# A change to a kernel

A Trainium2 kernel in raw Bass. Each change is traced through the code before it is run; then its result is given, and at the end why.

## The inputs

From the reference program:

~~~python
D_MODEL = 1024
BATCH = 1
SEQ = 256
DEPTH = 2
HEAD_DIM = 64
MIX_HALF = D_MODEL // 2
SGU_GROUPS = 4
SGU_WIDTH = MIX_HALF
SGU_GROUP_DIM = SGU_WIDTH // SGU_GROUPS
CHUNK = 128
DIFF_HEADS = MIX_HALF // (2 * HEAD_DIM)
DIFF_QK = DIFF_HEADS * 2 * HEAD_DIM
DIFF_V = DIFF_HEADS * 2 * HEAD_DIM
Q_BLOCK = 128
DIL_PAIRS = ((128, 1), (512, 4), (2048, 16))
DIL_GROUPS = len(DIL_PAIRS)
DIL_HEADS = MIX_HALF // HEAD_DIM
DIL_WIDTH = DIL_HEADS * HEAD_DIM
WIN_BLOCK = 128
CONV_WIDTH = MIX_HALF
CONV_K = 31
EVEN_IN = 2 * SGU_WIDTH + 2 * DIFF_QK + DIFF_V
ODD_IN = 2 * DIL_GROUPS * DIL_WIDTH + DIL_WIDTH + 2 * CONV_WIDTH
MIX_OUT = SGU_WIDTH + DIFF_V
N_EVEN = (DEPTH + 1) // 2
N_ODD = DEPTH // 2
N_EXPERTS = 16
N_EXPERT_GROUPS = 4
EXPERTS_PER_GROUP = N_EXPERTS // N_EXPERT_GROUPS
TOP_K = 2
EXPERT_FF = D_MODEL // 2
RMS_EPS = 1e-6
LN_EPS = 1e-5
kernel_name = 'hybrid_sgu_diffattn_dilated_conformer_moe'
~~~

The reference program's inputs, by name, type and shape:

~~~text
x: float32 [1, 256, 1024]
c: float32 [1, 1024]
norm1_g: float32 [2, 1024]
norm2_g: float32 [2, 1024]
ada_w: float32 [2, 1024, 6144]
ada_b: float32 [2, 6144]
ev_w_in: float32 [1, 1024, 2560]
ev_w_out: float32 [1, 1024, 1024]
sgu_ln_g: float32 [1, 512]
sgu_ln_b: float32 [1, 512]
sgu_w: float32 [1, 4, 128, 128]
sgu_b: float32 [1, 4, 128]
lam_q1: float32 [1, 64]
lam_k1: float32 [1, 64]
lam_q2: float32 [1, 64]
lam_k2: float32 [1, 64]
diff_subln_g: float32 [1, 128]
od_w_in: float32 [1, 1024, 4608]
od_w_out: float32 [1, 1024, 1024]
conv_w: float32 [1, 31, 512]
conv_b: float32 [1, 512]
conv_ln_g: float32 [1, 512]
conv_ln_b: float32 [1, 512]
router_w: float32 [1024, 16]
router_b: float32 [16]
moe_w_gu: float32 [2, 16, 1024, 1024]
moe_w_down: float32 [2, 16, 512, 1024]
final_g: float32 [1024]
~~~

## The kernel

This version passes the check below. Parts that the changes do not touch are left out, as marked.

~~~python
from contextlib import ExitStack
import concourse.bass as bass
from concourse import mybir
ALU = mybir.AluOpType
ACT = mybir.ActivationFunctionType
AX = mybir.AxisListType.X
F32 = mybir.dt.float32
F32R = mybir.dt.float32r
I32 = mybir.dt.int32
P = 128
D = 1024
KC = D // P
T = 2
# ... lines 14 to 16 left out
W = 512
# ... lines 18 to 33 left out
BLOCK = [(0,), (1,), (2,), (3, 4), (5,), (5,), (6, 7)] + [(k,) for k in range(8, 14)] + [(14, 15)]
# ... lines 35 to 37 left out
BLOCKS = len(BLOCK)
def columns(b):
    return [POS] if b == SECOND else list(BLOCK[b])
def body_items(ada):
    out = [("A", a) for a in (range(4) if ada else (10, 11))]
    out += [("X", 0), ("X", 1), ("D", 0), ("X", 2), ("D", 1), ("Y", 2), ("D", 2)]
    for b in range(NATURAL, BLOCKS + 1):
        if b < BLOCKS and b != SECOND:
# ... lines 46 to 48 left out
        if b < BLOCKS and b != SECOND:
# ... lines 50 to 65 left out
def y_uses():
    out = [("H", g, n) for g, n, k in FIRST_ROWS if k == 2]
    for b in range(BLOCKS):
# ... lines 69 to 71 left out
    return out + [("D", BLOCKS - 1)]
def t_uses():
    out = [("H", g, n) for g, n, k in FIRST_ROWS if k == 3]
    for b in range(BLOCKS):
# ... lines 76 to 78 left out
        if b % 2 == 1 or b == BLOCKS - 1:
            out.append(("PT", b // 2))
    return out + [("T", BLOCKS - 1)]
# ... lines 82 to 102 left out
        self.before = at // PANELS
# ... lines 104 to 132 left out
def trunk(nc, x, cols, rows, router_b, ada_w, ev_w_in, ev_w_out, sgu_w, od_w_in, od_w_out, w_gu, w_down,
          final_g, out):
    ctx = ExitStack()
    with ctx:
# ... lines 137 to 140 left out
        ring = sb("ring", [P, PANELS, KC * W])
        xs = sb("xs", [P, T, D])
        xh = sb("xh", [P, T, D])
# ... lines 144 to 152 left out
        flag = sb("flag", [P, 2], I32)
# ... lines 154 to 161 left out
        bank = [ctx.enter_context(nc.psum_tensor(f"bank{b}", [P, 512], F32)) for b in range(8)]
        mixT = xh[:, :, :].rearrange("p t (a n) -> p (t a) n", n=2 * P)
# ... lines 164 to 181 left out
        ssq, rms_t, rstd = sm(8, 2), sm(10, 2), sm(12, 2)
        shift = lambda l, s, c: mod[:, l, 24 * s + c:24 * s + c + 1]
        scale = lambda l, s, c: mod[:, l, 24 * s + 8 + c:24 * s + 9 + c]
# ... lines 185 to 231 left out
        acc_even = [gb[:, 1, 0:W], gb[:, 1, W:2 * W]]
        acc_odd = [gb[:, 0, 0:W], gb[:, 0, W:2 * W]]
        acc_experts = acc_odd + [gb[:, 1, W:2 * W], view(512, W)]
# ... lines 235 to 244 left out
        x_hi, x_lo = sb("x_hi", [P, T, D], F32R), sb("x_lo", [P, T, D], F32R)
# ... lines 246 to 251 left out
        front = [[view(o, KC * P) for o in (1024, 4096, 5120, 6144)],
                 [xh[:, 0, :], xh[:, 1, :], gb[:, 0, :], view(3072, KC * P)]]
# ... lines 254 to 263 left out
        router_sum = view(0, 2 * P)
# ... lines 265 to 280 left out
        router_part, router_out, pick_step = (sem(n) for n in ("router_part", "router_out", "pick_step"))
        quarter, xh_dve = sem("quarter"), sem("xh_dve")
# ... lines 283 to 285 left out
        x_ready, ssq_ready, pow_done, xh_ready, xT_ready = (sem(n) for n in (
            "x_ready", "ssq_ready", "pow_done", "xh_ready", "xT_ready"))
        hT_dve, hT_act = sem("hT_dve"), sem("hT_act")
# ... lines 289 to 300 left out
        lgm_ready, pr_ready, oh_ready, flag_ready = (sem(n) for n in ("lgm_ready", "pr_ready", "oh_ready", "flag_ready"))
# ... lines 302 to 308 left out
        hi_ready, lo_ready = sem("hi_ready"), sem("lo_ready")
# ... lines 310 to 315 left out
        ada_v = [ada_w[l].rearrange("(c p) (s j m) -> s j p c m", p=P, s=3, m=W) for l in range(2)]
# ... lines 317 to 323 left out
        def built(l, j):
            return (BLOCKS // 2) * l + j + 1
        def mapped(l, g):
            return len(GROUPS) * l + g + 1
        def nth(l, b):
            return BLOCKS * l + b + 1
# ... lines 330 to 343 left out
        def _(sp):
# ... lines 345 to 348 left out
            def load_pre(l):
                offs = dict(EV_ORDER if l == 0 else OD_ORDER)
                for k, (kind, n) in enumerate(PRE[l]):
# ... lines 352 to 354 left out
                    elif kind == "in":
                        src = (ev_v if l == 0 else od_v)[:, :, offs[n]:offs[n] + W]
                    else:
                        src = out_v[l][:, :, n * W:(n + 1) * W]
# ... lines 359 to 368 left out
            def load_body(l):
                e = {k: k for k in range(NATURAL)}
                for at, (kind, k) in enumerate(BODY[l]):
# ... lines 372 to 374 left out
                    if (kind, k) == ("X", NATURAL):
                        sp.wait_ge(lo_ready, 2 * (l + 1))
# ... lines 377 to 382 left out
                    if k not in e:
                        if k == NATURAL:
                            sp.wait_ge(order_ready, l + 1)
                        e[k] = sp.value_load(order[0:1, k:k + 1], min_val=0, max_val=POS - 1)
# ... lines 387 to 403 left out
            def overflow(l):
                sp.wait_ge(flag_ready, l + 1)
                over = sp.value_load(flag[0:1, l:l + 1])
                with sp.If(over > 0):
                    end = BODY_AT[l] + len(BODY[l])
                    for at in range(end - PANELS, end):
                        sp.wait_ge(panel_done[at % PANELS], at // PANELS + 1)
                    with sp.Fori(0, POS) as e:
                        sp.wait_ge(ov_pe[l], e * 20 + 1)
                        sp.dma_start(rows4(0), gu_v[l][0, e]).then_inc(ov_in[l], 16)
                        sp.dma_start(rows4(1), gu_v[l][1, e]).then_inc(ov_in[l], 16)
                        sp.dma_start(rows4(2), dn_v[l][e]).then_inc(ov_in[l], 16)
                    sp.wait_ge(ov_pe[l], 20 * POS)
            sp.dma_start(col[:, :], cols).then_inc(cols_in, 16)
            for l in range(2):
                load_pre(l)
                load_body(l)
                overflow(l)
        @block.gpsimd
        def _(pool):
# ... lines 424 to 455 left out
            roots = [(rstd, rms_t), (mv[:, 2:3], mv[:, 3:4]), (mv[:, 2:3], mv[:, 3:4]),
                     (ms4[:, 4:8], ms4[:, 0:4]), (ms4[:, 4:8], ms4[:, 0:4]), (rstd, rms_t), (rstd, rms_t),
                     (mv[:, 2:4], mv[:, 0:2]), (rstd, rms_t), (rstd, rms_t)]
            def root(n):
                to, of = roots[n]
                pool.wait_ge(pow_asked, n + 1)
                pool.tensor_tensor(to, of, minus_half.to_broadcast([P, of.shape[1]]), ALU.pow).then_inc(pow_done, 1)
            root(0)
            pool.wait_ge(sguw_in, 16)
            pool.affine_select(out=sgw, in_=sgw, compare_op=ALU.is_ge, fill=0.0, base=0,
                               pattern=[[0, 4], [-1, P]], channel_multiplier=1).then_inc(sguw_masked, 1)
            for n in range(1, 5):
                root(n)
            pool.iota(slot_no.rearrange("p (a b) -> p a b", a=2), [[0, 2], [1, SLOTS]], base=1, channel_multiplier=0,
                      allow_small_or_imprecise_dtypes=True).then_inc(slots_ready, 1)
            for at, n, base in ((0, 2, 0), (2, 1, SORTED - 1), (3, 2, 2), (5, 6, 6), (11, 2, 4)):
                pool.iota(target[:, at:at + n], [[1, n]], base=base, channel_multiplier=0,
                          allow_small_or_imprecise_dtypes=True).then_inc(slots_ready, 1)
            pool.tensor_tensor(router_pick, ident[:, 0:16], ident[:, 32:48], ALU.add).then_inc(pick_step, 1)
            pool.wait_ge(pick_step, 1)
# ... lines 476 to 490 stand in the diff
        @block.tensor
        def _(pe):
            turn, misc = Turn(), Turn()
            def take(which):
                sems = turn_free if which is turn else misc_free
                if which.n:
                    pe.wait_ge(sems, which.value())
            def give(which, ins):
                ins.then_inc(turn_full if which is turn else misc_full, 1)
                which.tick()
            def transposes(blocks, which=None, rows_=P):
                which = which or turn
                b = bank[6] if which is turn else bank[7]
                take(which)
                for k, src in enumerate(blocks):
                    ins = pe.transpose(b[:, k * P:(k + 1) * P], src, ident[:, :])
                give(which, ins)
            def norm_T(ph):
# ... lines 509 to 523 stand in the diff
                    ins.then_inc(xT_ready, 1)
                if ph == 1:
                    next_row(3)
                if ph == 3:
                    keep_busy(1, bank[6])
                if ph % 2 == 1:
                    pe.wait_ge(hT_dve, 4 * (ph + 1))
                    pe.wait_ge(hT_act, 4 * (ph + 1))
            def keep_busy(n, b=bank[5]):
                for _ in range(n):
                    pe.matmul(b[:, :], ident[:, :], ident[:, :].unsqueeze(1).to_broadcast([P, 4, P]),
                              start=True, stop=True)
            def ada_sum(acc, pl):
                take(misc)
                pe.wait_ge(panel_done[pl.slot], pl.done)
                ins = column_sums(bank[7], 0, acc, ones[:, 0:1])
                give(misc, ins)
            def column_sums(b, at, acc, one):
                for m in range(4):
                    for g in range(0, P, 32):
                        ins = pe.matmul(b[g:g + 32, at + m:at + m + 1], acc[:, m * P + g:m * P + g + 32], one,
# ... lines 545 to 588 left out
                                        ident[:, :], start=True, stop=True)
                    give(misc, ins)
            def fill(l, f, part=None):
                p = f // 2
                kind, name, _ = FILLS[l][f]
                pl = pre_place(l, (kind, name))
                banks = [fill_bank(2 * p, l), fill_bank(2 * p + 1, l)]
                tokens = kind == "out" or name in ("v", "u", "vd")
                if f % 2 == 0 and f >= 4 and part != 1:
                    pe.wait_ge(*emptied(l, f - 4))
                    pe.wait_ge(*emptied(l, f - 3))
                conv_first = l == 1 and kind == "out"
                if conv_first and name == 0 and f % 2 == 0:
                    pe.wait_ge(dout_ready, 4)
                first, last = (4, 3) if conv_first else (0, KC - 1)
                half = 1 - f % 2 if conv_first else f % 2
                x_part, w = (mixT if kind == "out" else hT), panel(pl.slot)
                if f % 2 == 0:
                    pe.wait_ge(panel_in[pl.slot], pl.landed)
                first_c = 4 * half + (2 if part == 1 else 0)
# ... lines 609 to 618 stand in the diff
                                            start=(c == first), stop=(c == last), skip_group_check=True)
                        else:
                            for m in range(2):
                                ins = pe.matmul(banks[h][:, m * 256:(m + 1) * 256],
                                                w[:, c, (2 * h + m) * P:(2 * h + m + 1) * P], x_part[:, c, :],
                                                start=(c == 0 and m == 0), stop=(c == KC - 1), skip_group_check=True)
                if f % 2 == 1 and part != 0:
                    ins.then_inc(panel_done[pl.slot], 1)
            def attention(l, g, between):
                base = 6 * (g if l == 0 else g + 1)
                q, k = qT[g % 2], kT[g % 2]
                s_, p_ = (sc, pT) if l == 0 else (sc_o, pT_o)
                todo = list(between)
                for step in ATT_PE[l]:
                    if step == "F":
                        if todo:
                            for f in todo.pop(0):
                                f()
                        continue
                    j = int(step[1])
# ... lines 639 to 785 left out
            def route(l):
# ... lines 787 to 790 left out
                ins.then_inc(router_part, 1)
# ... lines 792 to 794 left out
                pe.wait_ge(router_out, l + 1)
                for t in range(T):
                    ins = pe.matmul(bank[7][:, t * 16:(t + 1) * 16], router_sum[:, t * P:(t + 1) * P], router_pick,
# ... lines 798 to 801 left out
                keep_busy(9 - l, bank[0])
# ... lines 803 to 809 left out
                if l == 0:
                    keep_busy(1, bank[0])
# ... lines 812 to 814 left out
            def gather(b, ccs, slots, w):
                for c, cc in enumerate(ccs):
                    for t in range(T):
                        for x_part in (x_hi, x_lo):
                            ins = pe.matmul(b[:, c * w:(c + 1) * w], x_part[:, t, cc * P:(cc + 1) * P],
                                            slots[:, t, 0:w], start=(t == 0 and x_part is x_hi),
                                            stop=(t == T - 1 and x_part is x_lo))
# ... lines 822 to 840 left out
            def down(b, aT, ws, ccs=range(4)):
                r, done = SLOTS // len(ws), []
                for cc in ccs:
                    for m in range(2):
                        for i, w in enumerate(ws):
                            o, a = 64 * m + r * i, 64 * (cc // 2) + r * i
                            ins = pe.matmul(b[o:o + r, :], aT[:, cc % 2, a:a + r], w[:, cc, W * m:W * m + W],
# ... lines 848 to 860 left out
            def experts(l):
# ... lines 862 to 907 left out
                def result(b):
# ... lines 909 to 911 left out
                    if b == BLOCKS - 1:
                        pe.wait_ge(half_in, 32 * (l + 1))
                        down(to, actT[b % 2], ws, range(2))
                        ccs = range(2, 4)
                    for pl in places:
                        pe.wait_ge(panel_in[pl.slot], pl.landed)
                    done = down(to, actT[b % 2], ws, ccs)
                    for ins, pl in zip(done, places):
                        ins.then_inc(first_done if b == FIRST else panel_done[pl.slot], 1)
                def scatter(b):
                    if l == 0 and b == 0:
                        pe.wait_ge(rows_added, 1)
                    pe.wait_ge(y_free, y_at(l, "D", b))
                    if b % 2 == 0:
                        pe.wait_ge(t_free, t_at(l, "PT", b // 2))
                    for t in range(T):
                        for m in range(2):
                            ins = scatter_part(pt[b // 2 % 2], b % 2, ysb[b % 2], t, m, b == 0, b == BLOCKS - 1)
                            if b == BLOCKS - 1:
                                ins.then_inc(tail_full, 1)
                pe.wait_ge(lo_ready, 2 * (l + 1))
# ... lines 933 to 938 stand in the diff
                    if b >= 2:
                        scatter(b - 2)
                    if b >= 1:
                        rows_of(b)
                        result(b - 1)
                    if b % 2 == 1 or b == BLOCKS - 1:
                        pe.wait_ge(pg_built, built(l, b // 2))
                        slots_T(fill_t("PT", b // 2), pg[b // 2 % 2], range(2 if b % 2 else 1)).then_inc(t_full, 1)
                    up(b, 1)
                    if b == 0:
                        rows_of(b)
                turn_act(BLOCKS - 1)
# ... lines 951 to 959 stand in the diff
                        d = e * 28
                        for q in range(4):
                            pe.wait_ge(ov_dve[l], d + (7 * q + 2))
                            slots_T(bank[3], pg[0], range(1))
                            gather(bank[2], range(KC), pcur[0], SLOTS).then_inc(ov_pe[l], 1)
                            pe.wait_ge(ov_dve[l], d + (7 * q + 3))
                            pe.wait_ge(ov_in[l], e * 48 + 48)
                            gate_up(bank[0], hg[0][:, 0:4, 0:SLOTS], [chunk_of(0)], True, False)
                            gate_up(bank[0], hg[0][:, 4:8, 0:SLOTS], [chunk_of(1)], False, True)[0].then_inc(ov_pe[l], 1)
                            pe.wait_ge(ov_dve[l], d + (7 * q + 4))
                            act_T(bank[3], act_t[0]).then_inc(ov_pe[l], 1)
                            pe.wait_ge(ov_dve[l], d + (7 * q + 5))
                            down(bank[2], actT[0], [rows4(2)])[0].then_inc(ov_pe[l], 1)
                            pe.wait_ge(ov_dve[l], d + (7 * q + 6))
                            for t in range(T):
                                for m in range(2):
                                    ins = scatter_part(pt[0], 0, ysb[0], t, m, True, True)
                            ins.then_inc(ov_pe[l], 1)
                    pe.wait_ge(ov_dve[l], 28 * POS)
            pe.wait_ge(consts, 2)
            norm_T(0)
            pe.wait_ge(cact_ready, 1)
            pe.wait_ge(part_ready, 1)
            for n in (0, 1):
                ada_row(n)
                keep_busy(1)
                ada_row_sum(n)
            keep_busy(1)
# ... lines 988 to 1001 stand in the diff
            def turn_copy(dst, n):
                act.wait_ge(turn_full, turn.value(1))
                turn.tick()
                act.activation(dst, n, ACT.Copy).then_inc(turn_free, 1)
            def square(ph, k):
                t, j = (k % 2, k // 2) if ph % 2 else (k // 2, k % 2)
                to = view(2048 + W * k, W) if ph % 2 else xh[:, t, j * W:(j + 1) * W]
                return act.activation(to, xs[:, t, j * W:(j + 1) * W], ACT.Square, accum_out=ssq4[:, t, j:j + 1])
            def squares(ph):
                if ph == 0:
                    act.wait_ge(x_in, 16)
                for k in range(4):
                    if ph % 2:
                        act.wait_ge(quarter, 4 * (ph // 2) + k + 1)
                    elif ph:
                        act.wait_ge(tail_free, 4 * (ph // 2 - 1) + k + 1)
                    ins = square(ph, k)
                ins.then_inc(ssq_ready, 1)
            def high_part(t):
# ... lines 1021 to 1040 stand in the diff
                t, hs, nh, nk = att_fill(l, j)
                act.wait_ge(score_out, n + 1)
                for v, h in enumerate(heads_of(hs)):
                    slope = 2.0 ** (-2 * (h // 2 + 1)) if l == 0 else 2.0 ** -(h + 1)
                    o = s_[n % 2][:, v * nk:(v + 1) * nk]
                    ins = act.activation(o, o, ACT.Exp, scale=slope, bias=nm[:, h:h + 1], accum_out=den[:, h:h + 1])
                ins.then_inc(p_ready, 1)
            def attention(l, g, between):
                base = 6 * (g if l == 0 else g + 1)
                s_, p_ = (sc, pT) if l == 0 else (sc_o, pT_o)
                todo = list(between)
                for step in ATT_ACT[l]:
                    j = int(step[1]) if len(step) > 1 else 0
                    n, t = base + j, att_fill(l, j)[0]
                    if step == "F":
                        if todo:
                            for f in todo.pop(0):
                                f()
                    elif step[0] == "S":
                        if l == 0:
                            exps(l, n, j, s_, nm_ev[:, t, :], den_ev[:, t, :])
# ... lines 1062 to 1066 left out
            def even():
# ... lines 1068 to 1070 left out
                for h in range(2):
                    wait_fill(act, 0, 2 + h)
                    for m in range(2):
                        c = 2 * h + m
                        for k in range(2):
                            r = slice(64 * k, 64 * k + 64)
                            ins = act.activation(qz[k][r, c, :], fill_bank(2 + h, 0)[r, m * 256:(m + 1) * 256], ACT.Copy,
                                                 scale=0.125 * 4.0 ** (c + 1))
# ... lines 1079 to 1081 left out
                for h in range(2):
                    wait_fill(act, 0, 4 + h)
                    act.activation(kT[0][:, 2 * h:2 * h + 2, :], fill_bank(4 + h, 0)[:, :].rearrange("p (c n) -> p c n", c=2),
                                   ACT.Copy).then_inc(fill_act[0], 1)
                def values_out():
                    for h in range(2):
                        wait_fill(act, 0, 6 + h)
                        act.activation(vv[:, h, :], fill_bank(6 + h, 0)[:, :], ACT.Copy).then_inc(fill_act[0], 1)
                def late_row_out(j):
                    pl = pre_place(0, ("ada", j))
                    act.wait_ge(panel_done[pl.slot], pl.done)
                    act.activation(acc_of(j), bank[j % 2][:, :], ACT.Copy).then_inc(late_out, 1)
# ... lines 1094 to 1104 left out
            def empty_odd(f):
# ... lines 1106 to 1110 left out
                elif name == "v":
                    ins = act.activation(vv[:, h, :], b[:, :], ACT.Copy)
                elif name[0] == "q":
                    for m in range(2):
                        c = 2 * h + m
                        ins = act.activation(qT[int(name[1]) % 2][:, c, :], b[:, m * 256:(m + 1) * 256], ACT.Copy,
                                             scale=qscale[:, c:c + 1])
                else:
                    ins = act.activation(kT[int(name[1]) % 2][:, 2 * h:2 * h + 2, :],
                                         b[:, :].rearrange("p (c n) -> p c n", c=2), ACT.Copy)
                ins.then_inc(fill_act[1], 1)
            def odd():
# ... lines 1123 to 1127 left out
                attention(1, 0, [[], [E(10), E(11)], [], [E(12), E(13)]])
                act.wait_ge(xc_ready, 1)
                act.activation(sg, conv, ACT.Square).then_inc(sq_ready, 1)
                def conv_out():
                    act.wait_ge(xn_ready, 1)
                    for c in range(4):
                        act.activation(mixT[:, 4 + c, :], conv[:, c, :], ACT.Silu, scale=col[:, C_CLG + c:C_CLG + c + 1],
                                       bias=col[:, C_CLB + c:C_CLB + c + 1]).then_inc(dout_ready, 1)
                attention(1, 1, [[], [E(14), E(15)], [conv_out], [E(16), E(17)]])
                def group_exp():
                    act.wait_ge(ediff_ready, 1)
                    act.activation(e_od, e_od, ACT.Exp).then_inc(e_ready, 1)
                attention(1, 2, [[], [], [group_exp]])
                for t in range(T):
                    mixed_T(0, t)
            def row_out(n):
                l, a = ROUTE_ROWS[n]
                pl = body_place(l, ("A", a))
                act.wait_ge(panel_done[pl.slot], pl.done)
                act.activation(acc_experts[n % 4], ROW_BANK[n][:, :], ACT.Copy).then_inc(acc_out, 1)
# ... lines 1148 to 1154 stand in the diff
                    w = width(g)
                    for c, cc in enumerate(chunks(g, n)):
                        ins = act.activation(hg_of[g][:, cc, 0:w], bank[k][:, c * w:(c + 1) * w], ACT.Identity,
                                             scale=scale(l, 1, cc), bias=shift(l, 1, cc))
                    ins.then_inc(y_free if k == 2 else t_free, 1)
                def turn_out(kind, n, dst, w):
                    act.wait_ge(t_full, t_at(l, kind, n))
                    act.activation(dst.rearrange("p a b -> p (a b)")[:, 0:w], bank[3][:, 0:w], ACT.Copy).then_inc(t_free, 1)
                def rows_of(b):
                    for g, n, k in ROWS_AT.get(b, []):
                        if n % 2 == 0:
                            rows_in_place(g, n, k)
                rows_in_place(0, 0, 2)
                for b in range(BLOCKS):
                    if b >= 1:
                        turn_out("T", b - 1, actT[(b - 1) % 2], 256)
                        rows_of(b)
                    if b % 2 == 1 or b == BLOCKS - 1:
                        turn_out("PT", b // 2, pt[b // 2 % 2], 512 if b % 2 else 256)
                    if b >= 2:
                        act.wait_ge(act_ready, nth(l, b - 2))
                    if b == FIRST:
                        act.wait_ge(first_done, 2 * l + 1)
                    elif b < 2:
                        act.wait_ge(front_done, 2 * l + b + 1)
                    else:
                        for k in BLOCK[b]:
                            pl = body_place(l, ("Y", k))
                            act.wait_ge(panel_done[pl.slot], pl.done)
                    act.activation(sil[b % 2], bank[b % 2][:, 0:256], ACT.Silu).then_inc(sil_ready, 1)
                    if b == 0:
                        rows_of(b)
                turn_out("T", BLOCKS - 1, actT[(BLOCKS - 1) % 2], 256)
            def overflow(l):
                act.wait_ge(flag_ready, l + 1)
                over = act.value_load(flag[0:1, l:l + 1])
                with act.If(over > 0):
                    with act.Fori(0, POS) as e:
                        for q in range(4):
                            act.wait_ge(ov_pe[l], e * 20 + (5 * q + 2))
                            act.activation(sil[0], bank[0][:, 0:256], ACT.Silu).then_inc(ov_act[l], 1)
                    act.wait_ge(ov_dve[l], 28 * POS)
                    for k in range(4):
                        ins = square(2 * l + 2, k)
                    ins.then_inc(ov_act[l], 1)
            act.dma_start(xs[:, :, :], x.rearrange("(t p) d -> p t d", p=P)).then_inc(x_in, 16)
# ... lines 1201 to 1204 left out
            for l in range(2):
# ... lines 1206 to 1210 left out
                row_out(4 * l)
                row_out(4 * l + 1)
                norm(2 * l + 1)
                route(l)
                experts(l)
                squares(2 * l + 2)
                overflow(l)
            for t in range(T):
                act.wait_ge(final_ready, t + 1)
                act.dma_start(out[t * P:(t + 1) * P, :], xh[:, t, :]).then_inc(out_sem, 16)
            act.wait_ge(out_sem, 32)
        @block.vector
        def _(dve):
# ... lines 1224 to 1253 left out
            def gate_row2_out(l):
                misc_in()
                dve.tensor_copy(gb[:, 1, 0:W], bank[7 - 2 * l][:, :]).then_inc(misc_free, 1)
            def gates_out(s, halves=(0, 1)):
                for h in halves:
                    misc_in()
                    dve.tensor_copy(gb[:, s, h * W:(h + 1) * W], bank[7][:, :]).then_inc(misc_free, 1)
# ... lines 1261 to 1266 left out
            def scale_up(l, s, cs):
                o = C_NG + 8 * (2 * l + s)
                dve.wait_ge(misc_free, misc.n)
                m = mod[:, l, 24 * s + 8 + cs[0]:24 * s + 9 + cs[-1]]
                return dve.scalar_tensor_tensor(out=m, in0=m, scalar=1.0, in1=col[:, o + cs[0]:o + cs[-1] + 1],
                                                op0=ALU.add, op1=ALU.mult)
            def open_phase(ph):
                scale_up(ph // 2, ph % 2, range(8)).then_inc(x_ready, 1)
            def distances():
                rem, away = oo[:, 0:256].bitcast(I32), oo[:, 256:512]
                for k, d in ((2, 4), (3, 16)):
                    step(dve.tensor_single_scalar(rem, idx, d - 1, ALU.bitwise_and))
                    step(dve.tensor_copy(away, rem))
                    step(dve.tensor_scalar(away, away, 1.0, BIG, ALU.min, ALU.mult))
                    dve.scalar_tensor_tensor(out=dist[:, k, :], in0=dist[:, 0, :], scalar=1.0 / d, in1=away,
                                             op0=ALU.mult, op1=ALU.add).then_inc(dist_done, 1)
                    dve.wait_ge(dist_done, k - 1)
            def rstd_of(ph):
                dve.wait_ge(ssq_ready, ph + 1)
                step(dve.tensor_tensor(ssq, ssq4[:, :, 0], ssq4[:, :, 1], ALU.add))
# ... lines 1287 to 1296 stand in the diff
                                      ALU.mult, ALU.add).then_inc(hT_dve, 1)
            def norm(ph):
                l, s = ph // 2, ph % 2
                if ph:
                    rstd_of(ph)
                tile_1(ph)
# ... lines 1303 to 1310 stand in the diff
                if n >= 2 and (l == 0 or n >= 8):
                    dve.wait_ge(turn_full, at_turn_of(l, n - 2))
                o = s_[n % 2].rearrange("p (h k) -> p h k", h=nh)
                if l == 0:
                    for m in range(2):
                        b = bank[4 + m][:, 2 * P * (n % 2):2 * P * (n % 2) + 2 * P].rearrange("p (h k) -> p h k", h=nh // 2)
                        ins = dve.tensor_tensor(s_[n % 2].rearrange("p (h m k) -> p h m k", m=2, k=nk)[:, :, m, :], b,
                                                dist[:, d:d + 1, 2 * P - nk:2 * P].to_broadcast([P, nh // 2, nk]), ALU.subtract)
                    step(ins)
                else:
                    step(dve.tensor_tensor(o, bank[4 + n % 2][:, :].rearrange("p (h k) -> p h k", h=nh),
                                           dist[:, d:d + 1, 2 * P - nk:2 * P].to_broadcast([P, nh, nk]), ALU.subtract))
                m = mx[:, t, hs]
                step(dve.tensor_reduce(m, o, AX, ALU.max))
                dve.tensor_tensor(nm[:, hs], m, nslope[:, l, hs], ALU.mult).then_inc(score_out, 1)
            def at_turn_of(l, n):
                if l == 0:
                    return 1 + n + 1
                return 1 + 6 + 4 + (n - 6) + 1
            def combine(n, j):
# ... lines 1331 to 1358 left out
            def residual(l, f, k):
# ... lines 1360 to 1363 left out
                dve.tensor_tensor(tmp, fill_bank(f + k, l)[:, :], gb[:, 0, j * W:(j + 1) * W], ALU.mult).then_inc(sem_, 1)
                dve.wait_ge(sem_, n)
                xx = xs[:, t, j * W:(j + 1) * W]
                dve.tensor_tensor(xx, xx, tmp, ALU.add).then_inc(quarter, 1)
                dve.wait_ge(quarter, 4 * l + k + 1)
            def even():
# ... lines 1370 to 1375 left out
                for t in range(T):
# ... lines 1377 to 1381 left out
                    step(dve.tensor_scalar(vn[:, t, :], vg[:, t, :], mv[:, 0:1], mv[:, 2:3], ALU.subtract, ALU.mult))
# ... lines 1383 to 1386 left out
                step(dve.tensor_tensor(lam_t[:, 0:1], lam_t[:, 3:4], lam_t[:, 2:3], ALU.subtract))
# ... lines 1388 to 1431 left out
            def odd():
# ... lines 1433 to 1517 left out
                def group_weights():
                    step(dve.tensor_tensor(nmin, nm_od[:, 0, :], nm_od[:, 1, :], ALU.min))
                    step(dve.tensor_tensor(nmin, nmin, nm_od[:, 2, :], ALU.min))
                    dve.tensor_tensor(e_od, nmin.unsqueeze(1).to_broadcast([P, 3, 16]), nm_od, ALU.subtract)\
# ... lines 1522 to 1545 left out
            def route(l):
# ... lines 1547 to 1549 left out
                dve.tensor_tensor(lg, logits, one2[0].unsqueeze(2).to_broadcast([P, 2, 16]), ALU.subtract)\
# ... lines 1551 to 1615 left out
            def capacity(l):
# ... lines 1617 to 1623 left out
                dve.tensor_scalar(flag[:, l:l + 1], cmax[:, 0:1], 0.0, None, ALU.is_gt).then_inc(flag_ready, 1)
# ... lines 1625 to 1645 left out
            def rows_in_place(h, l, ccs, src, w):
                for c, cc in enumerate(ccs):
                    ins = dve.tensor_scalar(h[:, cc, 0:w], src[:, c * w:(c + 1) * w], scale(l, 1, cc), shift(l, 1, cc),
                                            ALU.mult, ALU.add)
                return ins
            def add_x(k):
                t, h = k // 2, k % 2
                xx = xs[:, t, h * W:(h + 1) * W]
                return dve.tensor_tensor(xx, bank[4 + k][:, :], xx, ALU.add)
            def experts(l):
                def activation(b):
                    dve.wait_ge(sil_ready, nth(l, b))
                    dve.tensor_tensor(act_t[b % 2], bank[b % 2][:, 256:512], sil[b % 2], ALU.mult).then_inc(act_ready, 1)
                def result(b):
                    if b == FIRST:
                        dve.wait_ge(first_done, 2 * l + 2)
                    else:
                        for k in BLOCK[b]:
                            pl = body_place(l, ("D", k))
                            dve.wait_ge(panel_done[pl.slot], pl.done)
                    dve.tensor_tensor(ysb[b % 2], bank[2][:, :], gb[:, 1, 0:W], ALU.mult).then_inc(y_free, 1)
                def rows(g, n, k):
                    dve.wait_ge(*((h_full, h_at(l, "H", g, n)) if k == 2 else (t_full, t_at(l, "H", g, n))))
                    rows_in_place(hg_of[g], l, chunks(g, n), bank[k], width(g)).then_inc(y_free if k == 2 else t_free, 1)
                rows(0, 1, 3)
                slot_gates(pg[0], rg, 0)
                capacity(l)
                if l == 1:
                    gate_row2_out(1)
                if l == 0:
                    dve.wait_ge(row_sum, 4)
                    dve.tensor_tensor(mod[:, 1, 0:16], bank[6][:, 0:16], col[:, C_ADAB + 48:C_ADAB + 64], ALU.add)\
                       .then_inc(rows_added, 1)
                for b in range(BLOCKS):
                    if b >= 2:
                        result(b - 2)
                    if b >= 1:
                        activation(b - 1)
                    for g, n, k in ROWS_AT.get(b, []):
                        if n % 2 == 1:
                            rows(g, n, k)
                    if b % 2 == 0 and b:
                        slot_gates(pg[b // 2 % 2], rgs, b // 2)
                    if b in SLOTS_AT:
                        slot_map(pcur[SLOTS_AT[b] % 2], rgs, SLOTS_AT[b])
                result(BLOCKS - 2)
                activation(BLOCKS - 1)
                dve.wait_ge(flag_ready, l + 1)
                over = dve.value_load(flag[0:1, l:l + 1])
                result(BLOCKS - 1)
                for k in range(4):
                    dve.wait_ge(tail_full, 4 * l + k + 1)
                    add_x(k).then_inc(tail_free, 1)
                return over
            def overflow(l, over):
                with dve.If(over > 0):
                    dve.wait_ge(tail_free, 4 * (l + 1))
                    with dve.Fori(0, POS) as e:
                        p, a = e * 20, e * 4
                        for q in range(4):
                            if q == 0:
                                ins = dve.tensor_copy(rcur, rover[:, :, bass.ds(e, 1)].rearrange("p t e -> p (t e)"))
                            else:
                                ins = dve.tensor_scalar(rcur, rcur, -float(SLOTS), None, ALU.add)
                            ins.then_inc(ov_dve[l], 1)
                            dve.wait_ge(ov_dve[l], e * 28 + (7 * q + 1))
                            for t in range(T):
                                dve.tensor_scalar(pcur[0][:, t, 0:SLOTS], slot_no[:, 0:SLOTS], rcur[:, t:t + 1], None,
                                                  ALU.is_equal)
                            for t in range(T):
                                ins = dve.tensor_scalar(pg[0][:, t, 0:P], slot_no, rcur[:, t:t + 1],
                                                        rg[:, 2 + t, bass.ds(e, 1)], ALU.is_equal, ALU.mult)
                            ins.then_inc(ov_dve[l], 1)
                            dve.wait_ge(ov_pe[l], p + (5 * q + 1))
                            dve.tensor_copy(pt[0][:, 0, :], bank[3][:, 0:256])
                            rows_in_place(hg[0], l, range(KC), bank[2], SLOTS).then_inc(ov_dve[l], 1)
                            dve.wait_ge(ov_act[l], a + (q + 1))
                            dve.tensor_tensor(act_t[0], bank[0][:, 256:512], sil[0], ALU.mult).then_inc(ov_dve[l], 1)
                            dve.wait_ge(ov_pe[l], p + (5 * q + 3))
                            dve.tensor_copy(actT[0].rearrange("p a b -> p (a b)"), bank[3][:, 0:256]).then_inc(ov_dve[l], 1)
                            dve.wait_ge(ov_pe[l], p + (5 * q + 4))
                            dve.tensor_tensor(ysb[0], bank[2][:, :], gb[:, 1, 0:W], ALU.mult).then_inc(ov_dve[l], 1)
                            dve.wait_ge(ov_pe[l], p + (5 * q + 5))
                            for k in range(4):
                                ins = add_x(k)
                            ins.then_inc(ov_dve[l], 1)
                    dve.wait_ge(ov_dve[l], 28 * POS)
                    dve.wait_ge(ov_act[l], 4 * POS + 1)
# ... lines 1734 to 1755 left out
            over = experts(0)
            dve.wait_ge(tail_free, 4)
            overflow(0, over)
# ... lines 1759 to 1764 left out
            over = experts(1)
            dve.wait_ge(tail_free, 8)
            overflow(1, over)
# ... lines 1768 to 1770 left out
            for t in range(T):
                dve.scalar_tensor_tensor(out=xh[:, t, :], in0=xs[:, t, :], scalar=rstd[:, t:t + 1], in1=fgrow,
# ... lines 1773 to 1802 left out
~~~

## The check

Each version is built for the chip and then run in the instruction-level simulator with its race detector on. The run must end, and the outputs must be finite and agree with the reference within bounds. A version can fail by a data race, a semaphore race, a deadlock, NaN or inf, wrong values, a read of memory that it has not written, or a refusal by the build. The simulator fills memory that was never written with NaN and refuses most reads of bytes that still belong to an earlier tile.

## Change 1, to the kernel above

~~~diff
--- before.py
+++ after.py
@@ -476,15 +476,8 @@
             pool.tensor_tensor(router_pick, router_pick, ident[:, 64:80], ALU.add).then_inc(pick_step, 1)
             pool.wait_ge(pick_step, 2)
             pool.tensor_tensor(router_pick, router_pick, ident[:, 112:128], ALU.add).then_inc(pick_step, 1)
-            def low_part(l):
-                for t in range(T):
-                    pool.wait_ge(hi_ready, 2 * l + t + 1)
-                    pool.tensor_tensor(x_lo[:, t, :], xh[:, t, :], x_hi[:, t, :].bitcast(F32), ALU.subtract)\
-                        .then_inc(lo_ready, 1)
             for n in range(5, 9):
                 root(n)
-                if n in (5, 8):
-                    low_part(n // 8)
             pool.wait_ge(front_done, 4)
             pool.dma_start(fgrow, final_g.partition_broadcast(P)).then_inc(fg_in, 16)
             root(9)
@@ -509,15 +502,14 @@
                 if ph == 1:
                     for n in range(3):
                         next_row(n)
-                if ph == 2:
-                    keep_busy(4, bank[0])
                 if ph == 3:
                     next_row(4)
                     next_row(5)
                     keep_busy(2, bank[6])
-                pe.wait_ge(xh_ready, ph + 1)
-                pe.wait_ge(xh_dve, ph + 1)
                 for b in range(4):
+                    if b % 2 == 0:
+                        pe.wait_ge(xh_ready, 2 * ph + b // 2 + 1)
+                        pe.wait_ge(xh_dve, 2 * ph + b // 2 + 1)
                     for k in range(4):
                         c, t = 2 * b + k // 2, k % 2
                         ins = pe.transpose(bank[b][:, k * P:(k + 1) * P], xh[:, t, c * P:(c + 1) * P], ident[:, :])
@@ -609,10 +601,10 @@
                 for c in range(first_c, first_c + (4 if part is None else 2)):
                     if p == 0 and l == 0 and c < 4:
                         pe.wait_ge(hT_dve, c + 1)
-                    if p == 0 and l == 1 and c == 0:
-                        pe.wait_ge(hT_dve, 12)
-                    if p == 0 and c >= 4:
-                        pe.wait_ge(hT_act, 8 * l + c - 3)
+                    if p == 0 and l == 0 and c >= 4:
+                        pe.wait_ge(hT_act, c - 3)
+                    if p == 0 and l == 1:
+                        pe.wait_ge(*((hT_act, 8 + c // 2 + 1) if c % 2 else (hT_dve, 8 + c // 2 + 1)))
                     for h in range(2):
                         if tokens:
                             ins = pe.matmul(banks[h][:, :], x_part[:, c, h * P:(h + 1) * P], w[:, c, :],
@@ -933,6 +925,9 @@
                 for g, n, k in FIRST_ROWS:
                     rows(g, n, k)
                 for b in range(BLOCKS):
+                    if b == BLOCKS - 3:
+                        pe.wait_ge(flag_ready, l + 1)
+                        over = pe.value_load(flag[0:1, l:l + 1])
                     up(b, 0)
                     if b >= 1:
                         turn_act(b - 1)
@@ -951,9 +946,10 @@
                 scatter(BLOCKS - 2)
                 result(BLOCKS - 1)
                 scatter(BLOCKS - 1)
-            def overflow(l):
-                pe.wait_ge(flag_ready, l + 1)
-                over = pe.value_load(flag[0:1, l:l + 1])
+                if l == 0:
+                    keep_busy(5, bank[0])
+                return over
+            def overflow(l, over):
                 with pe.If(over > 0):
                     pe.wait_ge(tail_free, 4 * (l + 1))
                     with pe.Fori(0, POS) as e:
@@ -988,14 +984,14 @@
             even()
             norm_T(1)
             route(0)
-            experts(0)
-            overflow(0)
+            over = experts(0)
+            overflow(0, over)
             norm_T(2)
             odd()
             norm_T(3)
             route(1)
-            experts(1)
-            overflow(1)
+            over = experts(1)
+            overflow(1, over)
         @block.scalar
         def _(act):
             turn = Turn()
@@ -1021,20 +1017,26 @@
                 act.activation(x_hi[:, t, :], xh[:, t, :], ACT.Copy).then_inc(hi_ready, 1)
             def norm(ph):
                 act.wait_ge(pow_done, NORM_ROOT[ph])
-                act.activation(xh[:, 0, :], xs[:, 0, :], ACT.Copy, scale=rstd[:, 0:1]).then_inc(xh_ready, 1)
+                for j in range(2):
+                    act.activation(xh[:, 0, j * W:(j + 1) * W], xs[:, 0, j * W:(j + 1) * W], ACT.Copy,
+                                   scale=rstd[:, 0:1]).then_inc(xh_ready, 1)
                 l, s = ph // 2, ph % 2
-                if ph == 1:
-                    row_out(2)
+                if s == 1:
+                    act.wait_ge(xh_ready, 2 * ph + 2)
+                    high_part(0)
                 act.wait_ge(x_ready, ph + 1)
-                for c in range(4, 8):
+                for c in (range(1, 8, 2) if ph else range(4, 8)):
                     act.wait_ge(xT_ready, 4 * ph + c // 2 + 1)
                     act.activation(hT[:, c, :], bank[c // 2][:, 256 * (c % 2):256 * (c % 2) + 256], ACT.Identity,
                                    scale=scale(l, s, c), bias=shift(l, s, c)).then_inc(hT_act, 1)
                 if s == 1:
+                    if ph == 1:
+                        row_out(2)
+                    act.wait_ge(xh_dve, 2 * ph + 2)
+                    high_part(1)
+                    act.wait_ge(router_part, l + 1)
+                    act.activation(router_sum, bank[6][:, 0:2 * P], ACT.Copy).then_inc(router_out, 1)
                     act.activation(sm(895, 1), ones[:, 0:1], ACT.Exp)
-                    if ph == 1:
-                        row_out(3)
-                    high_part(0)
             def mixed_T(c0, t):
                 turn_copy(mixT[:, c0:c0 + 4, t * P:(t + 1) * P], bank[6][:, :].rearrange("p (c n) -> p c n", c=4))
             def exps(l, n, j, s_, nm, den):
@@ -1148,7 +1150,8 @@
             def route(l):
                 act.wait_ge(lgm_ready, l + 1)
                 act.activation(pr, lg, ACT.Exp).then_inc(pr_ready, 1)
-                high_part(1)
+                if l == 0:
+                    row_out(3)
             def experts(l):
                 def rows_in_place(g, n, k):
                     act.wait_ge(*((h_full, h_at(l, "H", g, n)) if k == 2 else (t_full, t_at(l, "H", g, n))))
@@ -1287,10 +1290,12 @@
                 dve.tensor_scalar(rms_t, ssq, 1.0 / D, RMS_EPS, ALU.mult, ALU.add).then_inc(pow_asked, 1)
             def tile_1(ph):
                 dve.wait_ge(pow_done, NORM_ROOT[ph])
-                dve.tensor_scalar(xh[:, 1, :], xs[:, 1, :], rstd[:, 1:2], None, ALU.mult).then_inc(xh_dve, 1)
+                for j in range(2):
+                    dve.tensor_scalar(xh[:, 1, j * W:(j + 1) * W], xs[:, 1, j * W:(j + 1) * W], rstd[:, 1:2], None,
+                                      ALU.mult).then_inc(xh_dve, 1)
             def hT_rows(ph):
                 l, s = ph // 2, ph % 2
-                for c in range(4):
+                for c in (range(0, 8, 2) if ph else range(4)):
                     dve.wait_ge(xT_ready, 4 * ph + c // 2 + 1)
                     dve.tensor_scalar(hT[:, c, :], bank[c // 2][:, 256 * (c % 2):256 * (c % 2) + 256],
                                       scale(l, s, c), shift(l, s, c),
@@ -1303,8 +1308,10 @@
                 dve.wait_ge(x_ready, ph + 1)
                 hT_rows(ph)
                 if s == 1:
-                    dve.wait_ge(router_part, l + 1)
-                    dve.tensor_copy(router_sum, bank[6][:, 0:2 * P]).then_inc(router_out, 1)
+                    for t in range(T):
+                        dve.wait_ge(hi_ready, 2 * l + t + 1)
+                        dve.tensor_tensor(x_lo[:, t, :], xh[:, t, :], x_hi[:, t, :].bitcast(F32), ALU.subtract)\
+                           .then_inc(lo_ready, 1)
             def scores(l, n, j, s_, nm, d):
                 t, hs, nh, nk = att_fill(l, j)
                 dve.wait_ge(score_done, n + 1 if l else n + 2 - n % 2)
~~~

### Trace

1. Hunks in order.
- Pool: `low_part` is removed; Pool no longer writes `x_lo` or increments `lo_ready`.
- `norm_T`: the ph 2 `keep_busy(4, bank[0])` is gone. The `xh_ready` and `xh_dve` waits become two per phase, at b = 0 and 2.
- `fill`: waits on `hT_dve`/`hT_act` are rewritten for l = 1.
- PE `experts`: the `flag` load moves to b = BLOCKS-3; `keep_busy(5, bank[0])` is added for l = 0; `over` is returned and passed to `overflow`.
- ACT `norm`: xh tile 0 is written in halves, odd hT chunks are taken for ph > 0, `row_out(2)`, `high_part(0)` and `high_part(1)` move, and ACT now writes `router_sum`.
- ACT `route`: `row_out(3)` replaces `high_part(1)`.
- DVE: tile 1 is written in halves, even hT chunks are taken for ph > 0, and DVE writes `x_lo` in place of `router_sum`.

2. Is each half of xh covered by its wait? ACT adds 2 to `xh_ready` per phase and DVE adds 2 to `xh_dve`. At ph 0, b = 0 waits 1 and b = 2 waits 2; at ph 3 the values are 7 and 8. Banks b = 0, 1 use c = 0..3, columns 0..511, which is exactly half j = 0. Banks 2 and 3 use columns 512..1023, half j = 1. The chunks match. A hidden wait on either semaphore elsewhere would now be weaker; none is printed.

3. Could the earlier start overwrite a bank that is still read? Each engine emits its first xh half after its earlier PSUM reads in queue order, and both depend on `pow_done`, which follows the squares of the updated `xs`. Banks 0 to 3 have no later reader before the transposes in the printed lines.

4. hT counts. ph 0: ACT c = 4..7 and DVE c = 0..3, four each. ph 1: ACT 1, 3, 5, 7 and DVE 0, 2, 4, 6, four each, so both stand at 8 and `4 * (ph + 1)` is met. ph 2: c = 0 waits `hT_dve` 9, c = 1 `hT_act` 9, c = 4 `hT_dve` 11, c = 7 `hT_act` 12. DVE's third increment is c = 4 and ACT's fourth is c = 7. Every chunk is covered by its own producer.

5. Do ACT and DVE meet in a bank? For ph > 0, c = 0 on DVE reads `bank[0]` columns 0..255 and c = 1 on ACT reads columns 256..511 of it, both after `xT_ready` 4·ph+1. Before, DVE had banks 0 and 1 and ACT banks 2 and 3. Now nothing orders the two readers in any of the four banks. At ph 1 and 3 ACT first runs `high_part(0)`; at ph 2 it goes straight on, so overlap is likely. The Trainium skill's PSUM page says that two engines on one bank and quadrant collide, reads against reads included. These are reads of disjoint columns, so no bytes conflict. On silicon this is a fault; whether the simulator's detector counts a pair of reads is not shown. The old `score_done` wait of `n + 2 - n % 2` keeps a PE write away from a DVE read in a bank, which says nothing about two reads. This stays open.

6. x_hi and x_lo. ACT waits `xh_ready` 2·ph+2 (4 at ph 1), its own completed writes, then writes `x_hi[:, 0]`. `high_part(1)` waits `xh_dve` 4, which DVE reaches before it needs anything of ACT's hT work. DVE waits `hi_ready` 1 and 2 (3 and 4 in layer 1), then subtracts. Both operands are SBUF, all partitions, and are legal for DVE, bitcast included. `lo_ready` has one incrementer and reaches 2 and 4, the values PE and SP wait for.

7. May SP overwrite xh through `front[1]` too early? SP waits `lo_ready` 2·(l+1), which implies that DVE's reads and ACT's reads of xh for `x_hi` are done. DVE also waited all four `xT_ready` values, so PE's transposes are done. In layer 0, the squares of ph 2 write xh after `tail_free`, which descends from `lo_ready` through PE and `tail_full`. Reuse of `x_hi` and `x_lo` at ph 3 lies behind layer 0's gathers by the same chain.

8. router_sum. PE increments `router_part` after its sums in bank 6; ACT waits l+1, copies PSUM to `view(0, 256)` and increments `router_out`; PE waits that before its matmul. DVE's earlier scratch work precedes `hT_dve`, which `norm_T` at odd ph waits for before `route`, so the new writer is ordered after it. `router_out` has one incrementer. DVE no longer waits there, and its next data come from the logits behind `router_out`.

9. Is there a cycle? At ph 1, ACT runs `row_out(2)` before `router_part`; PE did `next_row(2)` before its transposes, so it is available. DVE waits `hi_ready` 2, which needs only `xh_dve` 4 and that row. `row_out(3)` now follows `lgm_ready` 1, which needs the logits. If PE waited for row 3's `acc_out` before the logits there would be a hang; lines 792 to 794, 803 to 809 and 812 to 814 and `ROW_BANK` are left out. The printed demand for the rows is DVE's `row_sum` 4 in `experts(0)`, after the logits, and does not close a cycle. Destination `view(512, 512)` is disjoint from `router_sum`.

10. The flag load. BLOCKS is 14, so PE loads at b = 11. DVE runs `capacity(l)` before its block loop, needing only `rows(0, 1, 3)`, whose PE side precedes the PE loop. `flag_ready` therefore arrives without block 11. Column l of `flag` is written once per layer, and the value is used by `pe.If` after the loop as DVE already does.

11. `keep_busy(5, bank[0])`: the last even block is 12. ACT's SiLU of it precedes DVE's product, and the printed loop has PE call `turn_act(12)` at b = 13, which needs that product. Block 13 is in bank 1. No reader of bank 0 remains, and the overflow branch writes bank 0 later on the same engine.

12. Removed Pool work: the roots at n = 5..8 keep their `pow_asked` order, and no printed Pool wait depended on `low_part`. The ph 2 `keep_busy` carried no wait.

13. Weighing: counts, handovers and the reuse of xh, `x_hi` and `x_lo` close. The riskiest new access is ACT's read of `bank[c // 2]` beside DVE's; each is ordered after its PE write by the `xT_ready` wait, but not against the other. A pass is expected if the detector looks for writes; otherwise a bank conflict is met first, at ph 1. Second is the unseen `acc_out` wait around row 3. The forecast leans to a pass, with the bank sharing as the main doubt.

Verdict before the run: it passes the check (chance of passing: 62 in 100).

### Result

The version failed with a data race.

~~~text
PsumBankConflict: PSUM bank conflict (core 0): Activation READ(bank0) and the earlier DVE READ(bank0) both use PSUM bank 0, partitions 0-31, and nothing orders them: the earlier instruction is DVE instruction #171 and engine Activation is only synchronized with DVE instructions through #169.
Prior Instruction I-6225 : DVE TensorScalarPtr wait:S[xT_ready]>=5 out=[dt.float32@hT_set:[[2048, 128], [1, 256]]] in=[dt.float32@bank0_set:[[512, 128], [1, 256]], dt.float32@mod_set+32:[[96, 128], [1, 1]], dt.float32@mod_set+24:[[96, 128], [1, 1]]] op0=AluOpType.mult reverse0=False op1=AluOpType.add reverse1=False apply_transpose=False is_tensor_scalar_addr=False is_scalar_tensor_tensor=False is_tensor_tensor_scan=False negate_second_output=False  update:S[hT_dve]++1
Current Instruction I-5353 : ACT Activation wait:S[xT_ready]>=5 out=[dt.float32@hT_set+256:[[2048, 128], [1, 256]]] in=[dt.float32@bank0_set+256:[[512, 128], [1, 256]], dt.float32@mod_set+25:[[96, 128], [1, 1]], dt.float32@mod_set+33:[[96, 128], [1, 1]], 0] func=ActivationFunctionType.Identity  update:S[hT_act]++1
~~~

## Trying a fix

Step 5 found this. At ph 1, Activation reads columns 256..511 (c = 1) and DVE #171 columns 0..255 (c = 0) of bank 0; both wait `xT_ready` 5, and DVE is known only through #169. Each bank needs one reader; `fill` needs matching waits, likely before reusing banks 0 and 1.

~~~diff
--- before.py
+++ after.py
@@ -604,6 +604,9 @@
                     if p == 0 and l == 0 and c >= 4:
                         pe.wait_ge(hT_act, c - 3)
-                    if p == 0 and l == 1:
-                        pe.wait_ge(*((hT_act, 8 + c // 2 + 1) if c % 2 else (hT_dve, 8 + c // 2 + 1)))
+                    if p == 0 and l == 1 and c == 0:
+                        pe.wait_ge(hT_dve, 10)
+                        pe.wait_ge(hT_act, 10)
+                    if p == 0 and l == 1 and c >= 4:
+                        pe.wait_ge(hT_act if c >= 6 else hT_dve, 11 + c % 2)
                     for h in range(2):
                         if tokens:
@@ -1026,5 +1029,5 @@
                     high_part(0)
                 act.wait_ge(x_ready, ph + 1)
-                for c in (range(1, 8, 2) if ph else range(4, 8)):
+                for c in ((2, 3, 6, 7) if ph else range(4, 8)):
                     act.wait_ge(xT_ready, 4 * ph + c // 2 + 1)
                     act.activation(hT[:, c, :], bank[c // 2][:, 256 * (c % 2):256 * (c % 2) + 256], ACT.Identity,
@@ -1296,5 +1299,5 @@
             def hT_rows(ph):
                 l, s = ph // 2, ph % 2
-                for c in (range(0, 8, 2) if ph else range(4)):
+                for c in ((0, 1, 4, 5) if ph else range(4)):
                     dve.wait_ge(xT_ready, 4 * ph + c // 2 + 1)
                     dve.tensor_scalar(hT[:, c, :], bank[c // 2][:, 256 * (c % 2):256 * (c % 2) + 256],
~~~

For ph > 0 DVE alone reads banks 0 and 2 and ACT alone banks 1 and 3, with four increments each as before. In `fill`, counts 10 and 10 cover c = 0..3 and free banks 0 and 1; counts 11 and 12 cover c = 4, 5 on `hT_dve` and 6, 7 on `hT_act`. The risks are left-out bank maps and the moved `row_out` calls, which could bring another bank conflict or a hang. A pass is more likely than not. Chance of passing: 76 in 100.

The patched version passed the check.

The run confirms that the patched version passes; it was not run on a chip. The patch cures the fault, because the hT reads of DVE and ACT no longer share a bank at any ph > 0. It gives up the per-chunk waits of `fill` in layer 1 for chunks 0 to 3: c = 0 now waits for all four, as it did before the change with `hT_dve` 12. Chunks 4 to 7 keep a wait each. That extra order rests on a guess that `fill_bank` reuses banks 0 and 1, and no run tested that hunk alone.

## Why change 1 failed

The Trainium skill's PSUM page gives the deciding rule: two engines must not access one bank and 32-partition quadrant at once, reads against reads included, even at disjoint columns. Before the change the split itself protected these lines: DVE took c = 0..3 in banks 0 and 1, ACT c = 4..7 in banks 2 and 3. On a chip, overlapping reads raise `PSUM_COLLISION` and mostly return wrong data.

The trace in hindsight. Step 5 found the exact pair, in the right banks, and quoted the skill's rule "reads against reads included". It then left the case open because "whether the simulator's detector counts a pair of reads is not shown". It had already called the pair a fault on silicon. The check's text does not say which pairs the race detector counts, but an unordered pair that the page forbids should have been weighed as a probable failure, and the message shows that two reads count. The two `range` expressions with `bank[c // 2]` were enough before the run.

Step 13 compounded this by expecting a pass "if the detector looks for writes", a condition that nothing supported.

Step 9 says that `hi_ready` 2 needs only `xh_dve` 4 and the row. It also stands behind ACT's `x_ready` and `xT_ready` waits, but DVE's `lo_ready` work is needed for none of these, so no cycle follows. Step 9's doubt about `row_out(3)` did not materialise: the patch leaves those lines as they were, and the patched version ended its run. The counts of step 4 are right for the failing version.

To carry over. When work on PSUM chunks is redistributed between ACT and DVE, map each chunk to its bank and require one reading engine per bank and quadrant or an ordering wait; a shared wait on the PE producer and disjoint columns do not order two readers.
